# A change to a kernel

A Trainium2 kernel in raw Bass. Each change is traced through the code before it is run; then its result is given, and at the end why.

## The inputs

From the reference program:

~~~python
D_MODEL = 1024
BATCH = 1
SEQ = 256
DEPTH = 1
CHUNK = 64
MIX_WIDTH = D_MODEL
ATT_WIDTH = D_MODEL // 2
HD = 64
N_Q = ATT_WIDTH // HD
N_KV = 2
GROUP = N_Q // N_KV
ML_WIDTH = MIX_WIDTH - ATT_WIDTH
ML_H = 4
ML_D = ML_WIDTH // ML_H
CONV_W = 4
ROPE_THETA = 10000.0
ATT_Q_W = N_Q * HD
ATT_KV_W = N_KV * HD
IN_SIZES = (ATT_Q_W, ATT_KV_W, ATT_KV_W, ML_WIDTH, ML_WIDTH, ML_WIDTH, ML_WIDTH, ML_H, ML_H)
IN_WIDTH = ATT_Q_W + 2 * ATT_KV_W + 4 * ML_WIDTH + 2 * ML_H
N_MEM = 256
MEM_HEADS = 4
MEM_HD = D_MODEL // MEM_HEADS
N_EXPERTS = 32
TOP_K = 4
D_FF = D_MODEL
SWIGLU_LIMIT = 7.0
SWIGLU_ALPHA = 1.702
MOE_BLOCK = 256
DEEPNORM_ALPHA = (2.0 * DEPTH) ** 0.25
DEEPNORM_BETA = (8.0 * DEPTH) ** -0.25
LN_EPS = 1e-5
kernel_name = 'hybrid_swa_mlstm_moe_encoder_layer'
_drawn_inputs = setup_inputs
def setup_inputs(seed: int = 0) -> dict:
    key = jax.random.key(seed)
    ks = iter(jax.random.split(key, 32))
    nrm = lambda shape: jax.random.normal(next(ks), shape, jnp.float32)
    L = DEPTH
    beta = DEEPNORM_BETA
    col_scale = np.concatenate([
        np.ones(ATT_Q_W + ATT_KV_W), np.full(ATT_KV_W, beta),
        np.ones(2 * ML_WIDTH), np.full(ML_WIDTH, beta), np.ones(ML_WIDTH + 2 * ML_H)]).astype(np.float32)
    return {
        'x': nrm((BATCH, SEQ, D_MODEL)),
        'mem': nrm((BATCH, N_MEM, D_MODEL)),
        'w_in': nrm((L, D_MODEL, IN_WIDTH)) * (D_MODEL ** -0.5) * jnp.asarray(col_scale),
        'conv_w': nrm((L, CONV_W, 2 * ML_WIDTH)) * (CONV_W ** -0.5),
        'conv_b': 0.02 * nrm((L, 2 * ML_WIDTH)),
        'attn_sinks': 0.5 * nrm((L, N_Q)),
        'b_igate': 0.1 * nrm((L, ML_H)),
        'b_fgate': jnp.linspace(3.0, 6.0, ML_H)[None, :] + 0.1 * nrm((L, ML_H)),
        'mlstm_norm_w': 1.0 + 0.02 * nrm((L, ML_WIDTH)),
        'w_out': nrm((L, MIX_WIDTH, D_MODEL)) * (MIX_WIDTH ** -0.5) * beta,
        'ln1_g': 1.0 + 0.02 * nrm((L, D_MODEL)),
        'ln1_b': 0.02 * nrm((L, D_MODEL)),
        'w_cq': nrm((L, D_MODEL, D_MODEL)) * (D_MODEL ** -0.5),
        'w_ck': nrm((L, D_MODEL, D_MODEL)) * (D_MODEL ** -0.5),
        'w_cv': nrm((L, D_MODEL, D_MODEL)) * (D_MODEL ** -0.5) * beta,
        'w_co': nrm((L, D_MODEL, D_MODEL)) * (D_MODEL ** -0.5) * beta,
        'ln2_g': 1.0 + 0.02 * nrm((L, D_MODEL)),
        'ln2_b': 0.02 * nrm((L, D_MODEL)),
        'w_router': nrm((L, D_MODEL, N_EXPERTS)) * (D_MODEL ** -0.5),
        'b_router': 0.01 * nrm((L, N_EXPERTS)),
        'w_gu': nrm((L, N_EXPERTS, D_MODEL, 2 * D_FF)) * (D_MODEL ** -0.5) * beta,
        'b_gu': 0.02 * nrm((L, N_EXPERTS, 2 * D_FF)),
        'w_down': nrm((L, N_EXPERTS, D_FF, D_MODEL)) * (D_FF ** -0.5) * beta,
        'b_down': 0.02 * nrm((L, N_EXPERTS, D_MODEL)),
        'ln3_g': 1.0 + 0.02 * nrm((L, D_MODEL)),
        'ln3_b': 0.02 * nrm((L, D_MODEL)),
    }
def setup_inputs(seed=0):
    import zlib
    import numpy as np
    out = dict(_drawn_inputs(seed))
    spreads = {}
    factors = {'conv_b': 8.0,
     'attn_sinks': 56.068,
     'b_igate': 64.0,
     'mlstm_norm_w': 23.522,
     'b_router': 7.414,
     'b_gu': 8.0,
     'b_down': 6.277,
     'ln3_g': 8.03,
     'ln3_b': 7.986}
    for name, (base, spread) in spreads.items():
        noise = np.random.default_rng([zlib.crc32(name.encode()), seed]).standard_normal(out[name].shape)
        drawn = base * np.exp(spread * noise) if base else spread * noise
        out[name] = __import__('jax').numpy.asarray(drawn.astype(out[name].dtype))
    for name, factor in factors.items():
        out[name] = (out[name] * factor).astype(out[name].dtype)
    return out
~~~

## The kernel

This version passes the check below. Parts that the changes do not touch are left out, as marked.

~~~python
from contextlib import ExitStack
import concourse.bass as bass
from concourse import mybir
F32 = mybir.dt.float32
BF16 = mybir.dt.bfloat16
I32 = mybir.dt.int32
U32 = mybir.dt.uint32
ALU = mybir.AluOpType
ACT = mybir.ActivationFunctionType
AX_X = mybir.AxisListType.X
P = 128
D = 1024
SEQ = 256
TT = SEQ // P
KT = D // P
CHUNK = 64
NCHUNK = SEQ // CHUNK
HD = 64
# ... lines 19 to 25 left out
MEM_H = 4
MEM_HD = D // MEM_H
N_EXP = 32
# ... lines 29 to 32 left out
DEEPNORM_ALPHA = 2.0 ** 0.25
LN_EPS = 1e-5
BIG = 1.0e30
C_AQ, C_AK, C_AV, C_MQ, C_MK, C_MV, C_MO, C_GATE = 0, 512, 640, 768, 1280, 1792, 2304, 2816
# ... lines 37 to 48 stand in the diff
def front_slot(piece):
    n = PIECES.index(piece)
    return n % FRONT_SLOTS, n // FRONT_SLOTS + 1
def layer_program(nc, x, xT, memT, w_in, conv_p, early, early_par, late, w_out, ln_p, w_cq, w_ck, w_cv, w_co,
                  w_router, b_router, w_gu, b_gu, w_down, b_down, out):
    with ExitStack() as ctx:
        def sb(name, shape, dt=F32):
# ... lines 56 to 69 stand in the diff
        late_c = sb("late_c", [P, L_W])
        ones = sb("ones", [P, P])
        router_w = sb("router_w", [P, KT, N_EXP])
        brow = sb("brow", [P, N_EXP])
        convp = sb("convp", [P, 8, CONV_W + 1])
        gate_w = sb("gate_w", [P, KT, 8])
# ... lines 76 to 82 stand in the diff
        mqT = qbuf[:, 1024:2048].rearrange("p (m t) -> p m t", m=4)
        hm = qbuf[:, 1024:2048].rearrange("p (t h d) -> p t h d", t=TT, h=ML_H)
# ... lines 85 to 94 stand in the diff
        diag = S6[:, 2048:3072].rearrange("p (t h s) -> p t h s", t=TT, h=ML_H)
        qrot = S6[:, 3072:4096].rearrange("p (m t) -> p m t", m=4)
        mkT = S7[:, 0:1024].rearrange("p (m t) -> p m t", m=4)
        mv1 = S7[:, 1024:2056].rearrange("p (t h d) -> p t h d", t=TT, h=ML_H)
        sigo = S7[:, 2056:3080].rearrange("p (t n) -> p t n", t=TT)
# ... lines 100 to 105 left out
        ident = late_c[:, L_ID:L_ID + P]
        strict = late_c[:, L_STRICT:L_STRICT + P]
        iota = late_c[:, L_IOTA:L_IOTA + SLOTS]
        e_rows = late_c[0:N_EXP, L_ROWS:L_ROWS + 2 * P].rearrange("p (i m) -> p i m", i=2)
        e_both = late_c[0:N_EXP, L_ESTRICT:L_ESTRICT + 2 * N_EXP]
        bgu_raw = memK[:].rearrange("p k t -> p (k t)")
        bgu_rest = memV[:].rearrange("p k t -> p (k t)")
        m0 = memT_sb[:].rearrange("p k t -> p (k t)")
# ... lines 114 to 120 stand in the diff
        hotg = m0[:, 1664:1920].rearrange("p (t f s) -> p t f s", t=TT, f=2)
        gcl = k0[:, 0:512]
        ucl = k0[:, 512:1024]
# ... lines 124 to 128 left out
        bdown = ebuf[0:N_EXP, 0:D]
        gT = ebuf[0:N_EXP, 1024:1024 + SEQ].rearrange("p (t n) -> p t n", t=TT)
# ... lines 131 to 143 left out
        first = qbuf[:, 841:842]
# ... lines 145 to 149 left out
        npass_i = qbuf[:, 920:952].bitcast(I32)
        cum_i = qbuf[:, 952:984].bitcast(I32)
# ... lines 152 to 170 left out
        lst = sm[:, 220:244].rearrange("p (t c s) -> p t c s", t=TT, c=2)
        lag = sm[:, 244:248].rearrange("p (t s) -> p t s", t=TT)
        lrs = sm[:, 248:250]
        cmax = sm[:, 250:258]
        csum = sm[:, 258:266]
        lnt = sm[:, 266:282]
        nwt = sm[:, 282:298]
        epsc = sm[:, 298:299]
        slot_landed = [sem(f"slot_landed{i}") for i in range(RING)]
        mixer_done = sem("mixer_done")
        x_landed, xT_landed, memT_landed = sem("x_landed"), sem("xT_landed"), sem("memT_landed")
        early_landed, par_landed, late_landed = sem("early_landed"), sem("par_landed"), sem("late_landed")
        conv_landed, gatew_landed, bgu_landed = sem("conv_landed"), sem("gatew_landed"), sem("bgu_landed")
        router_landed, ln_landed, bdown_landed = sem("router_landed"), sem("ln_landed"), sem("bdown_landed")
        zero_done = sem("zero_done")
        pair_ready = [sem("pair_ready0"), sem("pair_ready1")]
        gates_ready, cum_ready, logf_ready = sem("gates_ready"), sem("cum_ready"), sem("logf_ready")
        exp1, ln1s = sem("exp1"), sem("ln1s")
        diag_ready, crow_ready, mdiag_ready, mrow_ready = sem("diag_ready"), sem("crow_ready"), sem("mdiag_ready"), sem("mrow_ready")
        decay_ready, sraw_ready, wts_ready, num_ready = sem("decay_ready"), sem("sraw_ready"), sem("wts_ready"), sem("num_ready")
        sig_ready, qk_ready = sem("sig_ready"), sem("qk_ready")
        fm_ready, dmin_ready, hvar_ready, hln_ready, hm_ready = sem("fm_ready"), sem("dmin_ready"), sem("hvar_ready"), sem("hln_ready"), sem("hm_ready")
        rope_ready = sem("rope_ready")
        sco_ready, sco_read, pmax_ready, pexp_ready, prob_ready = sem("sco_ready"), sem("sco_read"), sem("pmax_ready"), sem("pexp_ready"), sem("prob_ready")
        pT_ready, pT_read = sem("pT_ready"), sem("pT_read")
        hmT_ready = sem("hmT_ready")
        var_ready, lnlog_ready, rstd_ready, normed = sem("var_ready"), sem("lnlog_ready"), sem("rstd_ready"), sem("normed")
        cs_ready, cmax_ready, cexp_ready, cprob_ready, cpT_ready, cpT_read = (sem("cs_ready"), sem("cmax_ready"), sem("cexp_ready"),
                                                                           sem("cprob_ready"), sem("cpT_ready"), sem("cpT_read"))
        bgu_split = sem("bgu_split")
        logit_ready, rmax_ready, rexp_ready, sel_ready, rank_ready = sem("logit_ready"), sem("rmax_ready"), sem("rexp_ready"), sem("sel_ready"), sem("rank_ready")
        npass_ready, base_ready, gT_ready, gT_read, tables_ready = sem("npass_ready"), sem("base_ready"), sem("gT_ready"), sem("gT_read"), sem("tables_ready")
        chunk_used = [sem(f"chunk_used{c}") for c in range(EXP_CHUNKS)]
# ... lines 204 to 210 stand in the diff
        stored, final_ready = sem("stored"), sem("final_ready")
# ... lines 212 to 228 stand in the diff
        def unit_banks(u):
            p_ = PAIR_COUNT[u][0]
# ... lines 231 to 236 stand in the diff
        @block.sync
        def _(sp):
            sp.dma_start(gate_w[:], columns(w_in, C_GATE, 8)).then_inc(gatew_landed, 16)
# ... lines 240 to 246 stand in the diff
                if n == 3:
                    sp.dma_start(memT_sb[:], memT.rearrange("(k p) t -> p k t", p=P)).then_inc(memT_landed, 16)
            def load_chunk(e, c, n):
# ... lines 250 to 282 stand in the diff
            sp.wait_ge(stored, 16 * TT)
        @block.gpsimd
        def _(pool):
            steps_done = [0]
            def link(ins):
                steps_done[0] += 1
                ins.then_inc(pool_step, 1)
                pool.wait_ge(pool_step, steps_done[0])
# ... lines 291 to 296 left out
            nc.gpsimd.dma_start(res[:], x.rearrange("(t p) n -> p t n", p=P)).then_inc(x_landed, 16)
            pool.wait_ge(zero_done, 1)
            for i in range(3):
                nc.gpsimd.dma_start(bgu_raw[N_EXP * i:N_EXP * (i + 1), :], b_gu).then_inc(bgu_landed, 16)
            nc.gpsimd.dma_start(router_w[:], w_router.rearrange("(k p) n -> p k n", p=P)).then_inc(router_landed, 16)
            nc.gpsimd.dma_start(brow[:], b_router.rearrange("(o n) -> o n", o=1).to_broadcast([P, N_EXP])).then_inc(router_landed, 16)
# ... lines 303 to 319 left out
        def _(pe):
            mm = nc.tensor.matmul
            def open_unit(u):
                i = UNITS.index(u)
                if i > 1:
                    wait_taken(pe, UNITS[i - 2])
                return unit_banks(u)
            def close_unit(u, ins):
                ins.then_inc(pair_ready[PAIR_COUNT[u][0]], 1)
            def landed(piece):
                s, n = front_slot(piece)
                pe.wait_ge(slot_landed[s], 16 * n)
                return slot_view(s, SOURCE[piece][2])
            def project_T(u, rhs):
                banks = open_unit(u)
# ... lines 335 to 342 left out
            def project(u, lhs):
                banks = open_unit(u)
                w = landed(u)
                for t in range(TT):
                    for k in range(KT):
                        ins = mm(banks[t][:], lhs[:, k, t * P:(t + 1) * P], w[:, k, :], start=k == 0, stop=k == KT - 1)
                close_unit(u, ins)
# ... lines 350 to 450 left out
            close_unit("pv", ins)
            wait_taken(pe, "hmT")
            wait_taken(pe, "pv")
            project("wo0", tT)
# ... lines 455 to 469 stand in the diff
            project_T("cq1", tT)
            for u in ("cq0", "cq1", "ck0", "ck1"):
                wait_taken(pe, u)
            for h in range(MEM_H):
# ... lines 474 to 484 left out
            wait_taken(pe, "cv0")
            wait_taken(pe, "cv1")
            for i, u in enumerate(("oT0", "oT1")):
                b = open_unit(u)
                for q in range(4):
                    m = 4 * i + q
                    pe.wait_ge(cpT_read, m // 2 + 1)
                    for k in range(2):
                        ins = mm(b[q // 2][:, (q % 2) * 256:(q % 2) * 256 + 256], memV[:, k, m * P:(m + 1) * P], cPT[:, k, m // 2, :],
                                 start=k == 0, stop=k == 1)
# ... lines 495 to 508 stand in the diff
            pe.wait_ge(sel_ready, 1)
            mm(psum[4][:, 0:32], strict, selm[:, 0, :], start=True, stop=True)
            mm(psum[4][:, 32:64], ones[:], selm[:, 0, :], start=True, stop=False)
# ... lines 512 to 518 left out
            mm(psum[4][:, 193:194], e_rows[:, 1], npass[0:N_EXP], start=True, stop=True).then_inc(base_ready, 1)
            for t in range(TT):
                ins = nc.tensor.transpose(psum[5][0:N_EXP, t * P:(t + 1) * P], gfull[:, t, :], ident)
            ins.then_inc(gT_ready, 1)
            pe.wait_ge(gT_read, 1)
            pe.wait_ge(bdown_landed, 16)
# ... lines 525 to 531 stand in the diff
                        ins = mm(psum[6][64 * half:64 * half + 64, :], hot[:, t, :], res[:, t, 512 * half:512 * half + 512],
                                 start=t == 0, stop=t == 1, skip_group_check=True)
                ins.then_inc(gath_done, 1)
            def transpose_gathered():
                for c in range(4):
                    ins = nc.tensor.transpose(psum[5][:, c * P:(c + 1) * P], xrows[:, c * P:(c + 1) * P], ident)
                ins.then_inc(xgT_done, 1)
            def scatter(end=False):
                for t in range(TT):
# ... lines 541 to 548 stand in the diff
            pe.wait_ge(xrows_ready, 1)
            transpose_gathered()
            pe.wait_ge(bgu_split, 1)
# ... lines 552 to 554 left out
            def expert_pass(it, u):
                j = pe.snap(passes, min_val=0, max_val=MAX_PASSES)
                def chunk(c):
                    n = u * EXP_CHUNKS + c
# ... lines 559 to 565 stand in the diff
                sel = osel.to_broadcast([P, SLOTS])
                for b in range(2):
                    for half in range(2):
                        mm(psum[4 + b][64 * half:64 * half + 64, :], sel, bgu3[:, (2 * b + half) * 512:(2 * b + half + 1) * 512],
                           start=True, stop=False, skip_group_check=True)
                for c in range(4):
# ... lines 572 to 578 left out
                    ins.then_inc(chunk_used[c], 1)
                pe.wait_ge(y0_ready, j + 1)
                pe.wait_ge(y1_ready, j + 1)
# ... lines 582 to 587 left out
                for c in range(4):
                    ins = nc.tensor.transpose(psum[4][:, c * P:(c + 1) * P], act[:, c * P:(c + 1) * P], ident)
# ... lines 590 to 616 stand in the diff
            scatter(end=True)
        @block.scalar
        def _(act_e):
            steps_done = [0]
            af = nc.scalar.activation
            def link(ins):
                steps_done[0] += 1
                ins.then_inc(act_step, 1)
                act_e.wait_ge(act_step, steps_done[0])
            act_e.dma_start(early_c[:, E_PAR:E_W], early_par.rearrange("(o n) -> o n", o=1).to_broadcast([P, E_W - E_PAR])).then_inc(par_landed, 16)
            act_e.dma_start(early_c[:, 0:E_PAR], early).then_inc(early_landed, 16)
            act_e.dma_start(convp[:], conv_p).then_inc(conv_landed, 16)
            act_e.dma_start(late_c[:], late).then_inc(late_landed, 16)
            EXP_LN = "natural_log_exp_and_others"
            nc.scalar.preload_act_table_set(EXP_LN)
            act_e.wait_ge(exp1, 1)
            link(af(gneg, gneg, ACT.Exp))
            af(gln, gneg, ACT.Ln, bias=1.0).then_inc(ln1s, 1)
            wait_taken(act_e, "mq")
            af(sigq[:, 0:4], mqT, ACT.Sigmoid).then_inc(sig_ready, 1)
            wait_taken(act_e, "mk")
            af(sigq[:, 4:8], mkT, ACT.Sigmoid).then_inc(sig_ready, 1)
            wait_unit(act_e, "mo")
            for t in range(TT):
                af(sigo[:, t, :], unit_banks("mo")[t][:], ACT.Sigmoid).then_inc(taken["mo"], 1)
            act_e.wait_ge(mrow_ready, 1)
# ... lines 643 to 649 left out
            for t in range(TT):
                af(mv1[:, t, :, 0:P], unit_banks("mv")[t][:].rearrange("p (h d) -> p h d", h=ML_H), ACT.Copy).then_inc(taken["mv"], 1)
            wait_unit(act_e, "akav")
            af(av, unit_banks("akav")[1][:].rearrange("p (c d) -> p c d", c=NCHUNK), ACT.Copy).then_inc(taken["akav"], 1)
            def take_T(u, dst, which=(0, 1)):
                wait_unit(act_e, u)
                for i in which:
                    af(dst[:, 2 * i:2 * i + 2, :], unit_banks(u)[i][:].rearrange("p (m t) -> p m t", m=2), ACT.Copy).then_inc(taken[u], 1)
            take_T("aq", aqT)
            act_e.wait_ge(bgu_split, 1)
            take_T("ck0", memK[:, 0:4])
            for t in range(TT):
                act_e.wait_ge(sco_ready, t + 1)
                for i in range(2):
                    af(prob[:, t, 4 * i:4 * i + 4, :], psum[4 + 2 * t + i][:].rearrange("p (h k) -> p h k", h=4), ACT.Copy,
                       scale=float(HD) ** -0.5).then_inc(sco_read, 1)
            act_e.wait_ge(hvar_ready, 1)
            link(af(lnt[:, 0:8], hag[:, :, 1], ACT.Ln, bias=epsc))
            af(hrs, lnt[:, 0:8], ACT.Exp, scale=-0.5).then_inc(hln_ready, 1)
            take_T("ck1", memK[:, 4:8])
            for t in range(TT):
                act_e.wait_ge(pmax_ready, t + 1)
                af(prob[:, t], prob[:, t], ACT.Exp).then_inc(pexp_ready, 1)
                af(asnk[:, t], asnk[:, t], ACT.Exp).then_inc(pexp_ready, 1)
            for t in range(TT):
                act_e.wait_ge(pT_ready, t + 1)
                for i in range(2):
                    af(probT[:, t, 4 * i:4 * i + 4, :], psum[4 + 2 * t + i][:].rearrange("p (h q) -> p h q", h=4), ACT.Copy).then_inc(pT_read, 1)
            take_T("pv", tT[:, 0:4])
            def take_rows(u, i):
# ... lines 680 to 698 stand in the diff
                act_e.wait_ge(cmax_ready, h + 1)
                for t in range(TT):
                    j = h * TT + t
                    af(cP[:, h, t, :], psum[4 + h][:, t * N_MEM:(t + 1) * N_MEM], ACT.Exp, bias=cmax[:, j:j + 1], scale=float(MEM_HD) ** -0.5,
                       accum_out=csum[:, j:j + 1]).then_inc(cexp_ready, 1)
            for h in range(MEM_H):
                act_e.wait_ge(cpT_ready, h + 1)
# ... lines 706 to 713 stand in the diff
            act_e.wait_ge(gT_ready, 1)
            af(gT, psum[5][0:N_EXP, 0:SEQ].rearrange("p (t n) -> p t n", t=TT), ACT.Copy).then_inc(gT_read, 1)
            act_e.wait_ge(gath_done, 1)
            af(xrows, psum[6][:], ACT.Copy).then_inc(xrows_ready, 1)
            act_e.wait_ge(xgT_done, 1)
            af(m0[:, 0:512], psum[5][:], ACT.Copy).then_inc(xg_ready, 1)
            act_e.wait_ge(tables_ready, 1)
            total = act_e.value_load(cum_i[0:1, N_EXP - 1:N_EXP], min_val=1, max_val=MAX_PASSES)
            nc.scalar.preload_act_table(ACT.Sigmoid)
            with act_e.Fori(0, total) as j:
                act_e.wait_ge(gcl_ready, j + 1)
                af(sgm, gcl, ACT.Sigmoid, scale=SWIGLU_ALPHA).then_inc(sgm_ready, 1)
                act_e.wait_ge(scT_done, j + 1)
                af(scatT, psum[7][:, 0:SEQ], ACT.Copy).then_inc(scT_ready, 1)
                act_e.wait_ge(gath_done, j + 2)
                af(xrows, psum[6][:], ACT.Copy).then_inc(xrows_ready, 1)
                act_e.wait_ge(xgT_done, j + 2)
                af(m0[:, 0:512], psum[5][:], ACT.Copy).then_inc(xg_ready, 1)
# ... lines 732 to 738 stand in the diff
            v = nc.vector
            def link(ins):
                steps_done[0] += 1
                ins.then_inc(dve_step, 1)
                dve.wait_ge(dve_step, steps_done[0])
# ... lines 744 to 752 left out
            v.scalar_tensor_tensor(out=logf, in0=gi[:, :, 4:8], scalar=0.0, in1=gln, op0=ALU.min, op1=ALU.subtract).then_inc(logf_ready, 1)
            def conv(u, dst, m0):
                dve.wait_ge(conv_landed, 16)
                wait_unit(dve, u)
                src = [unit_banks(u)[m // 2][:, (m % 2) * 256:(m % 2) * 256 + 256] for m in range(4)]
                base = steps_done[0]
                for back in range(CONV_W):
                    for m in range(4):
                        tap = convp[:, m0 + m, CONV_W - 1 - back:CONV_W - back]
                        if back:
                            dve.wait_ge(dve_step, base + 4 * (back - 1) + m + 1)
# ... lines 764 to 838 left out
            def newton(y, var, n, tmp):
                link(v.tensor_tensor(tmp, y, y, ALU.mult))
                link(v.scalar_tensor_tensor(out=tmp, in0=var, scalar=epsc, in1=tmp, op0=ALU.add, op1=ALU.mult))
                link(v.tensor_scalar(tmp, tmp, -0.5, 1.5, ALU.mult, ALU.add))
                return v.tensor_tensor(y, y, tmp, ALU.mult)
            def window_softmax(t):
# ... lines 845 to 850 left out
                v.tensor_tensor(prob[:, t], prob[:, t], bc(amax[:, t].rearrange("p (h o) -> p h o", o=1), [P, N_Q, P]), ALU.subtract).then_inc(pmax_ready, 1)
# ... lines 852 to 857 left out
            for t in range(TT):
                hv = hm[:, t].rearrange("p h d -> p (h d)")
                v.tensor_tensor(hv, hv, sigo[:, t, :], ALU.mult).then_inc(hm_ready, 1)
            window_softmax(1)
            for t in range(TT):
# ... lines 863 to 866 left out
                v.tensor_tensor(prob[:, t], prob[:, t], bc(asum[:, t].rearrange("p (h o) -> p h o", o=1), [P, N_Q, P]), ALU.mult).then_inc(prob_ready, 1)
            wait_unit(dve, "hmT")
            for i in range(2):
# ... lines 870 to 906 stand in the diff
                link(v.reduce_max(cmax[:, j:j + 2], psum[4 + h][:].rearrange("p (t m) -> p t m", t=TT), AX_X))
                v.tensor_scalar(cmax[:, j:j + 2], cmax[:, j:j + 2], -float(MEM_HD) ** -0.5, None, ALU.mult).then_inc(cmax_ready, 1)
            for h in range(MEM_H):
                dve.wait_ge(cexp_ready, TT * (h + 1))
# ... lines 911 to 922 stand in the diff
            dve.wait_ge(router_landed, 32)
            wait_unit(dve, "logit")
            v.tensor_tensor(logits, unit_banks("logit")[0][:, 0:TT * N_EXP].rearrange("p (t e) -> p t e", t=TT),
                            bc(brow[:].rearrange("p (o e) -> p o e", o=1), [P, TT, N_EXP]), ALU.add).then_inc(taken["logit"], 1)
            wait_taken(dve, "logit")
# ... lines 928 to 930 left out
            v.tensor_scalar(rmax, top8[:, :, 0], -1.0, None, ALU.mult).then_inc(rmax_ready, 1)
# ... lines 932 to 976 left out
            def mark_gates(chain):
# ... lines 978 to 982 left out
                v.scalar_tensor_tensor(out=osel, in0=last, scalar=0.0, in1=began, op0=ALU.is_gt, op1=ALU.mult).then_inc(hotg_ready, 1)
# ... lines 984 to 988 left out
            v.memset(nwt[:, 14:15], 0.0).then_inc(aT_ready, 1)
# ... lines 990 to 992 left out
            with dve.Fori(0, total) as j:
                count = [0]
                def chain(ins):
                    count[0] += 1
                    ins.then_inc(dve_step, 1)
                    dve.wait_ge(dve_step, j * STEPS + (loop_base + count[0]))
                dve.wait_ge(gath_done, j + 1)
                mark_tokens(chain)
                dve.wait_ge(chunk_used[3], j + 1)
# ... lines 1002 to 1004 left out
                chain(v.tensor_tensor(sgm, sgm, gcl, ALU.mult))
                v.scalar_tensor_tensor(out=act, in0=ucl, scalar=1.0, in1=sgm, op0=ALU.add, op1=ALU.mult).then_inc(act_ready, 1)
                dve.wait_ge(aT_done, j + 1)
# ... lines 1008 to 1029 stand in the diff
    inv = (f(1.0) / (f(10000.0) ** (np.arange(0, HD, 2, dtype=f) / f(HD)))).astype(f)
    ang = np.arange(SEQ, dtype=f)[:, None] * inv[None, :]
    ang = np.concatenate([ang, ang], axis=-1).T
# ... lines 1033 to 1053 left out
    late[:N_EXP, L_ROWS:L_ROWS + P] = e[:, None] < np.tile(e, 4)[None, :]
    late[:N_EXP, L_ROWS + P:L_ROWS + 2 * P] = e[:, None] <= np.tile(e, 4)[None, :]
# ... lines 1056 to 1084 left out
~~~

## The check

Each version is built for the chip and then run in the instruction-level simulator with its race detector on. The run must end, and the outputs must be finite and agree with the reference within bounds. A version can fail by a data race, a semaphore race, a deadlock, NaN or inf, wrong values, a read of memory that it has not written, or a refusal by the build. The simulator fills memory that was never written with NaN and refuses most reads of bytes that still belong to an earlier tile.

## Change 1, to the kernel above

~~~diff
--- before.py
+++ after.py
@@ -37,12 +37,13 @@
 SLOTS = 64
 MAX_PASSES = N_EXP + (SEQ * TOP_K) // (SLOTS + 1)
 EXP_CHUNKS = 6
-UNROLL = 4
+UNROLL = 3
+LOOPS = N_EXP // UNROLL
 SLOT = 4096
-RING = 8
+RING = 9
 FRONT_SLOTS = 6
 PIECES = ["mq", "mk", "mo", "mv", "akav", "aq", "ck0", "ck1", "wo0", "wo1", "cv0", "cv1", "cq0", "cq1", "co0", "co1"]
-RING_ORDER = [6, 7, 4, 5, 0, 1, 2, 3]
+RING_ORDER = [6, 7, 4, 5, 0, 1, 2, 3, 8]
 E_TRI, E_ROT, E_COS, E_SIN, E_NEG, E_POS, E_PAR = 0, 128, 256, 512, 768, 896, 1024
 E_W = 1024 + 8 + 8 + ML_W
 L_ID, L_STRICT, L_IOTA, L_ESTRICT, L_EINCL, L_ROWS, L_W = 0, 128, 256, 320, 352, 384, 640
@@ -56,14 +57,16 @@
             return ctx.enter_context(nc.sbuf_tensor(name, shape, dt))
         def sem(name):
             return ctx.enter_context(nc.semaphore(name))
-        ring = sb("ring", [P, RING, SLOT])
-        xT_sb = sb("xT_sb", [P, KT * (CHUNK + SEQ)])
+        X_W = KT * (CHUNK + SEQ)
+        ring = sb("ring", [P, (RING - 1) * SLOT + X_W + 2048])
+        xT_sb = ring[:, (RING - 1) * SLOT:(RING - 1) * SLOT + X_W]
+        ebuf = ring[:, (RING - 1) * SLOT + X_W:]
+        XROWS = RING * SLOT - ((RING - 1) * SLOT + X_W)
         res = sb("res", [P, TT, D])
         memT_sb = sb("memT_sb", [P, KT, N_MEM])
         memK = sb("memK", [P, KT, N_MEM])
         memV = sb("memV", [P, 2, D])
         qbuf = sb("qbuf", [P, 2048])
-        ebuf = sb("ebuf", [P, 2048])
         akT = sb("akT", [P, CHUNK + SEQ])
         akrot = sb("akrot", [P, SEQ])
         lnp = sb("lnp", [P, 2048])
@@ -76,7 +79,9 @@
         bgu3 = sb("bgu3", [P, 2 * D_FF], BF16)
         sm = sb("sm", [P, 400])
         psum = [ctx.enter_context(nc.psum_tensor(f"bank{i}", [P, 512], F32)) for i in range(8)]
-        xT_pad = xT_sb[:].rearrange("p (k t) -> p k t", k=KT)
+        def slot_words(i):
+            return ring[:, i * SLOT:(i + 1) * SLOT]
+        xT_pad = xT_sb.rearrange("p (k t) -> p k t", k=KT)
         xk = xT_pad[:, :, CHUNK:]
         tT = xT_sb[:, 0:KT * SEQ].rearrange("p (k t) -> p k t", k=KT)
         aqT = qbuf[:, 0:1024].rearrange("p (m t) -> p m t", m=4)
@@ -85,10 +90,10 @@
         cqT = qbuf[:].rearrange("p (m t) -> p m t", m=8)
         decay = ebuf[:, 0:1536].rearrange("p (b h t) -> p b h t", b=3, h=ML_H)
         av = ebuf[:, 1536:2048].rearrange("p (c d) -> p c d", c=4)
-        cPT = ebuf[:].rearrange("p (m h t) -> p m h t", m=2, h=MEM_H)
+        cPT = ebuf.rearrange("p (m h t) -> p m h t", m=2, h=MEM_H)
         cP = memT_sb[:].rearrange("p k t -> p (k t)").rearrange("p (h t m) -> p h t m", h=MEM_H, t=TT)
-        S6 = ring[:, 6, :]
-        S7 = ring[:, 7, :]
+        S6 = slot_words(6)
+        S7 = slot_words(7)
         sigq = S6[:, 0:2048].rearrange("p (m t) -> p m t", m=8)
         prob = S6[:, 0:2048].rearrange("p (t h k) -> p t h k", t=TT, h=N_Q)
         probT = S6[:, 2048:4096].rearrange("p (t h q) -> p t h q", t=TT, h=N_Q)
@@ -114,7 +119,7 @@
         k0 = memK[:].rearrange("p k t -> p (k t)")
         v0 = memV[:].rearrange("p k t -> p (k t)")
         xg = m0[:, 0:512].rearrange("p (c h s) -> p h c s", c=4, h=2)
-        xrows = ebuf[:, 1536:2048]
+        xrows = ebuf[:, XROWS:XROWS + 512]
         eq = m0[:, 512:1024].rearrange("p (t k s) -> p t k s", t=TT, k=TOP_K)
         gq = m0[:, 1024:1536].rearrange("p (t k s) -> p t k s", t=TT, k=TOP_K)
         hot = m0[:, 1536:1664].rearrange("p (t s) -> p t s", t=TT)
@@ -204,7 +209,7 @@
         hot_ready, hotg_ready, gath_done, xg_ready = sem("hot_ready"), sem("hotg_ready"), sem("gath_done"), sem("xg_ready")
         h_ready, gcl_ready, sgm_ready, act_ready = sem("h_ready"), sem("gcl_ready"), sem("sgm_ready"), sem("act_ready")
         scT_done, scT_ready, aT_done, aT_ready = sem("scT_done"), sem("scT_ready"), sem("aT_done"), sem("aT_ready")
-        y1_done, y0_ready, y1_ready, scattered = sem("y1_done"), sem("y0_ready"), sem("y1_ready"), sem("scattered")
+        sums_open, y0_ready, y1_ready, scattered = sem("sums_open"), sem("y0_ready"), sem("y1_ready"), sem("scattered")
         xrows_ready, xgT_done = sem("xrows_ready"), sem("xgT_done")
         num_read, sum_ready, tail_step = sem("num_read"), sem("sum_ready"), sem("tail_step")
         dve_step, act_step, pool_step = sem("dve_step"), sem("act_step"), sem("pool_step")
@@ -212,17 +217,17 @@
         def columns(w, c0, n):
             return w[:, c0:c0 + n].rearrange("(k p) n -> p k n", p=P)
         def slot_view(s, n):
-            return ring[:, s, 0:KT * n].rearrange("p (k n) -> p k n", k=KT)
+            return slot_words(s)[:, 0:KT * n].rearrange("p (k n) -> p k n", k=KT)
         SOURCE = {"mq": (w_in, C_MQ, 512), "mk": (w_in, C_MK, 512), "mo": (w_in, C_MO, 512), "mv": (w_in, C_MV, 512),
                   "akav": (w_in, C_AK, 256), "aq": (w_in, C_AQ, 512)}
         for nm, w in (("ck", w_ck), ("wo", w_out), ("cv", w_cv), ("cq", w_cq), ("co", w_co)):
             for i in range(2):
                 SOURCE[f"{nm}{i}"] = (w, 512 * i, 512)
         gu_rows = w_gu.rearrange("e (c j p) n -> e c p j n", p=P, j=2)
-        down_rows = w_down.rearrange("e (c j p) n -> e c p j n", p=P, j=4)
+        down_cols = w_down.rearrange("e (k p) (c n) -> e c p k n", p=P, c=2)
         front_loads = [len(range(s, len(PIECES), FRONT_SLOTS)) if s < FRONT_SLOTS else 0 for s in range(RING)]
         UNITS = ["mq", "mk", "mo", "mv", "akav", "aq", "rotq", "rotk", "ck0", "ck1", "hmT", "pv", "wo0", "wo1",
-                 "cv0", "cv1", "x1T0", "x1T1", "cq0", "cq1", "oT0", "oT1", "co0", "co1", "x2T0", "x2T1", "logit"]
+                 "cv0", "cv1", "x1T0", "x1T1", "cq0", "cq1", "oT0", "oT1", "co_t0", "co_t1", "x2T0", "x2T1", "logit"]
         PAIR_COUNT = {u: (i % 2, i // 2 + 1) for i, u in enumerate(UNITS)}
         TAKES = {u: {"mq": 4, "mk": 4, "rotk": 1, "logit": 1}.get(u, 2) for u in UNITS}
         taken = {u: sem(f"taken_{u}") for u in UNITS}
@@ -231,6 +236,8 @@
             return psum[2 * p_], psum[2 * p_ + 1]
         def wait_unit(eng, u):
             eng.wait_ge(pair_ready[PAIR_COUNT[u][0]], PAIR_COUNT[u][1])
+        def wait_piece_used(eng, piece):
+            wait_unit(eng, "co_t1" if piece in ("co0", "co1") else piece)
         def wait_taken(eng, u):
             eng.wait_ge(taken[u], TAKES[u])
         block = ctx.enter_context(nc.Block())
@@ -240,7 +247,7 @@
             sp.dma_start(xk, xT.rearrange("(k p) t -> p k t", p=P)).then_inc(xT_landed, 16)
             for n, piece in enumerate(PIECES):
                 if n >= FRONT_SLOTS:
-                    wait_unit(sp, PIECES[n - FRONT_SLOTS])
+                    wait_piece_used(sp, PIECES[n - FRONT_SLOTS])
                 w, c0, width = SOURCE[piece]
                 s, _ = front_slot(piece)
                 sp.dma_start(slot_view(s, width), columns(w, c0, width)).then_inc(slot_landed[s], 16)
@@ -250,33 +257,38 @@
                 s = RING_ORDER[n % RING]
                 if c < 4:
                     src = gu_rows[e, c] if isinstance(e, int) else gu_rows[bass.ds(e, 1), c].rearrange("o p j n -> (o p) j n")
-                    dst = ring[:, s, :].rearrange("p (j n) -> p j n", j=2)
+                    dst = slot_words(s).rearrange("p (j n) -> p j n", j=2)
                 else:
-                    src = down_rows[e, c - 4] if isinstance(e, int) else down_rows[bass.ds(e, 1), c - 4].rearrange("o p j n -> (o p) j n")
-                    dst = ring[:, s, :].rearrange("p (j n) -> p j n", j=4)
+                    src = down_cols[e, 5 - c] if isinstance(e, int) else down_cols[bass.ds(e, 1), 5 - c].rearrange("o p k n -> (o p) k n")
+                    dst = slot_words(s).rearrange("p (k n) -> p k n", k=KT)
                 sp.dma_start(dst, src).then_inc(slot_landed[s], 16)
             for n in range(UNROLL * EXP_CHUNKS):
                 s = RING_ORDER[n % RING]
                 e, c = divmod(n, EXP_CHUNKS)
                 if n < RING:
-                    if s >= FRONT_SLOTS:
+                    if s < FRONT_SLOTS:
+                        wait_piece_used(sp, PIECES[max(i for i in range(len(PIECES)) if i % FRONT_SLOTS == s)])
+                    elif s < RING - 1:
                         sp.wait_ge(mixer_done, 1)
                     else:
-                        wait_unit(sp, PIECES[max(i for i in range(len(PIECES)) if i % FRONT_SLOTS == s)])
+                        sp.wait_ge(sums_open, 1)
                 else:
                     if n == RING:
                         sp.wait_ge(tables_ready, 1)
                     pe_, pc_ = divmod(n - RING, EXP_CHUNKS)
                     sp.wait_ge(chunk_used[pc_], sp.value_load(cum_i[0:1, pe_:pe_ + 1], min_val=1, max_val=MAX_PASSES))
                 load_chunk(e, c, n)
-            with sp.Fori(1, N_EXP // UNROLL) as it:
-                for n in range(UNROLL * EXP_CHUNKS):
-                    u, c = divmod(n, EXP_CHUNKS)
-                    back = n + UNROLL * EXP_CHUNKS - RING
-                    pu, pc_ = divmod(back, EXP_CHUNKS)
-                    sp.wait_ge(chunk_used[pc_], sp.value_load(cum_i[0:1, bass.ds(it * UNROLL + (pu - UNROLL), 1)],
-                                                              min_val=1, max_val=MAX_PASSES))
-                    load_chunk(it * UNROLL + u, c, n)
+            def load_later(e0, chunks):
+                before = [divmod(n + UNROLL * EXP_CHUNKS - RING, EXP_CHUNKS) for n in range(chunks)]
+                passes_till = {pu: sp.value_load(cum_i[0:1, bass.ds(e0 + (pu - UNROLL), 1)], min_val=1, max_val=MAX_PASSES)
+                               for pu in sorted({pu for pu, _ in before})}
+                for n, (pu, pc_) in enumerate(before):
+                    sp.wait_ge(chunk_used[pc_], passes_till[pu])
+                    sp.nop(nofuse=True)
+                    load_chunk(e0 + n // EXP_CHUNKS, n % EXP_CHUNKS, n)
+            with sp.Fori(1, LOOPS) as it:
+                load_later(it * UNROLL, UNROLL * EXP_CHUNKS)
+            load_later(LOOPS * UNROLL, (N_EXP % UNROLL) * EXP_CHUNKS)
             for t in range(TT):
                 sp.wait_ge(final_ready, t + 1)
                 sp.dma_start(out[t * P:(t + 1) * P, :], res[:, t, :]).then_inc(stored, 16)
@@ -455,15 +467,14 @@
             project("wo1", tT)
             project("cv0", memT_sb)
             project("cv1", memT_sb)
-            def transpose_rows(u0, u1, done):
-                for t in range(TT):
-                    pe.wait_ge(normed, done + t + 1)
-                    u = (u0, u1)[t]
-                    b = open_unit(u)
-                    for k in range(KT):
-                        ins = nc.tensor.transpose(b[k // 4][:, (k % 4) * P:(k % 4) * P + P], res[:, t, k * P:(k + 1) * P], ident)
-                    close_unit(u, ins)
-            transpose_rows("x1T0", "x1T1", 0)
+            def transpose_rows(u, t, done):
+                pe.wait_ge(normed, done + t + 1)
+                b = open_unit(u)
+                for k in range(KT):
+                    ins = nc.tensor.transpose(b[k // 4][:, (k % 4) * P:(k % 4) * P + P], res[:, t, k * P:(k + 1) * P], ident)
+                close_unit(u, ins)
+            transpose_rows("x1T0", 0, 0)
+            transpose_rows("x1T1", 1, 0)
             wait_taken(pe, "x1T0")
             wait_taken(pe, "x1T1")
             project_T("cq0", tT)
@@ -495,14 +506,19 @@
                 close_unit(u, ins)
             wait_taken(pe, "oT0")
             wait_taken(pe, "oT1")
-            project("co0", tT)
-            project("co1", tT)
-            transpose_rows("x2T0", "x2T1", TT)
-            wait_taken(pe, "x2T0")
-            wait_taken(pe, "x2T1")
+            w_halves = [landed("co0"), landed("co1")]
+            for t in range(TT):
+                banks = open_unit(f"co_t{t}")
+                for i in range(2):
+                    for k in range(KT):
+                        ins = mm(banks[i][:], tT[:, k, t * P:(t + 1) * P], w_halves[i][:, k, :], start=k == 0, stop=k == KT - 1)
+                close_unit(f"co_t{t}", ins)
             pe.wait_ge(router_landed, 32)
-            b = open_unit("logit")
-            for t in range(TT):
+            for t in range(TT):
+                transpose_rows(f"x2T{t}", t, TT)
+                wait_taken(pe, f"x2T{t}")
+                if t == 0:
+                    b = open_unit("logit")
                 for k in range(KT):
                     ins = mm(b[0][:, t * N_EXP:(t + 1) * N_EXP], tT[:, k, t * P:(t + 1) * P], router_w[:, k, :], start=k == 0, stop=k == KT - 1)
             close_unit("logit", ins)
@@ -525,7 +541,8 @@
             wait_taken(pe, "logit")
             for t in range(TT):
                 for d in range(2):
-                    mm(psum[2 * t + d][:], gT[:, t, :], bdown[:, d * 512:(d + 1) * 512], start=True, stop=False, skip_group_check=True)
+                    ins = mm(psum[2 * t + d][:], gT[:, t, :], bdown[:, d * 512:(d + 1) * 512], start=True, stop=False, skip_group_check=True)
+            ins.then_inc(sums_open, 1)
             def gather():
                 for t in range(TT):
                     for half in range(2):
@@ -541,8 +558,8 @@
                     for d in range(2):
                         ins = mm(psum[2 * t + d][:], scatT[:, t * P:(t + 1) * P], ysb[:, d * 512:(d + 1) * 512], start=False, stop=end,
                                  skip_group_check=True)
-                if end:
-                    ins.then_inc(scattered, 1)
+                        if end:
+                            ins.then_inc(scattered, 1)
             pe.wait_ge(hot_ready, 1)
             gather()
             pe.wait_ge(gT_read, 1)
@@ -559,7 +576,7 @@
                     s = RING_ORDER[n % RING]
                     turn = n // RING + 1
                     pe.wait_ge(slot_landed[s], it * (16 * UNROLL * EXP_CHUNKS // RING) + 16 * (front_loads[s] + turn))
-                    return ring[:, s, :]
+                    return slot_words(s)
                 pe.wait_ge(aT_ready, j + 1)
                 pe.wait_ge(hotg_ready, j + 1)
                 pe.wait_ge(xg_ready, j + 1)
@@ -590,27 +607,28 @@
                 ins.then_inc(aT_done, 1)
                 pe.wait_ge(hot_ready, j + 2)
                 gather()
-                wd = [chunk(4).rearrange("p (j n) -> p j n", j=4), chunk(5).rearrange("p (j n) -> p j n", j=4)]
                 pe.wait_ge(aT_ready, j + 2)
                 pe.wait_ge(scT_ready, j + 2)
                 for d in (1, 0):
+                    wd = chunk(5 - d).rearrange("p (k n) -> p k n", k=KT)
                     if d == 0:
                         pe.wait_ge(xrows_ready, j + 2)
                         transpose_gathered()
                     for c in range(4):
                         for half in range(2):
                             ins = mm(psum[6 + d][64 * half:64 * half + 64, :], actT[:, c * P + half * 64:c * P + half * 64 + 64],
-                                     wd[half][:, c, d * 512:(d + 1) * 512], start=c == 0, stop=c == 3, skip_group_check=True)
-                            if d == 0 and c == 3:
-                                ins.then_inc(chunk_used[4 + half], 1)
-                    if d == 1:
-                        ins.then_inc(y1_done, 1)
+                                     wd[:, 4 * half + c, :], start=c == 0, stop=c == 3, skip_group_check=True)
+                    ins.then_inc(chunk_used[5 - d], 1)
                 pe.reg_add(passes, passes, 1)
-            with pe.Fori(0, N_EXP // UNROLL) as it:
+            def all_passes(it, u):
+                n_passes = pe.value_load(npass_i[0:1, bass.ds(it * UNROLL + u, 1)], min_val=1, max_val=SEQ // SLOTS)
+                with pe.Fori(0, n_passes):
+                    expert_pass(it, u)
+            with pe.Fori(0, LOOPS) as it:
                 for u in range(UNROLL):
-                    n_passes = pe.value_load(npass_i[0:1, bass.ds(it * UNROLL + u, 1)], min_val=1, max_val=SEQ // SLOTS)
-                    with pe.Fori(0, n_passes):
-                        expert_pass(it, u)
+                    all_passes(it, u)
+            for u in range(N_EXP % UNROLL):
+                all_passes(LOOPS, u)
             total = pe.snap(passes, min_val=1, max_val=MAX_PASSES)
             pe.wait_ge(y0_ready, total + 1)
             pe.wait_ge(y1_ready, total + 1)
@@ -680,19 +698,20 @@
                 wait_unit(act_e, u)
                 for t in range(TT):
                     af(memV[:, t, 512 * i:512 * i + 512], unit_banks(u)[t][:], ACT.Copy).then_inc(taken[u], 1)
-            def rstd(first):
-                for t in range(TT):
-                    act_e.wait_ge(var_ready, first + t + 1)
-                    link(af(lnt[:, 8 + t:9 + t], lag[:, t, 1:2], ACT.Ln, bias=epsc))
-                    af(lrs[:, t:t + 1], lnt[:, 8 + t:9 + t], ACT.Exp, scale=-0.5).then_inc(lnlog_ready, 1)
-            def take_transposed(u0, u1):
-                for t, u in enumerate((u0, u1)):
-                    wait_unit(act_e, u)
-                    af(tT[:, 4:8, t * P:(t + 1) * P], unit_banks(u)[1][:].rearrange("p (k t) -> p k t", k=4), ACT.Copy).then_inc(taken[u], 1)
-            rstd(0)
+            def rstd(first, t):
+                act_e.wait_ge(var_ready, first + t + 1)
+                link(af(lnt[:, 8 + t:9 + t], lag[:, t, 1:2], ACT.Ln, bias=epsc))
+                af(lrs[:, t:t + 1], lnt[:, 8 + t:9 + t], ACT.Exp, scale=-0.5).then_inc(lnlog_ready, 1)
+            def take_transposed(u, t, halves):
+                wait_unit(act_e, u)
+                for i in halves:
+                    af(tT[:, 4 * i:4 * i + 4, t * P:(t + 1) * P], unit_banks(u)[i][:].rearrange("p (k t) -> p k t", k=4), ACT.Copy).then_inc(taken[u], 1)
+            rstd(0, 0)
+            rstd(0, 1)
             take_rows("cv0", 0)
             take_rows("cv1", 1)
-            take_transposed("x1T0", "x1T1")
+            take_transposed("x1T0", 0, (1,))
+            take_transposed("x1T1", 1, (1,))
             take_T("cq0", cqT[:, 0:4])
             take_T("cq1", cqT[:, 4:8])
             for h in range(MEM_H):
@@ -706,8 +725,10 @@
                 af(cPT[:, :, h, :], psum[4 + h][:].rearrange("p (m t) -> p m t", m=2), ACT.Copy).then_inc(cpT_read, 1)
             take_T("oT0", tT[:, 0:4])
             take_T("oT1", tT[:, 4:8])
-            rstd(TT)
-            take_transposed("x2T0", "x2T1")
+            rstd(TT, 0)
+            take_transposed("x2T0", 0, (0, 1))
+            rstd(TT, 1)
+            take_transposed("x2T1", 1, (1,))
             act_e.wait_ge(rmax_ready, 1)
             for t in range(TT):
                 af(eg[:, t, :], top8[:, t, 0:TOP_K], ACT.Exp, bias=rmax[:, t:t + 1], accum_out=rsum[:, t:t + 1]).then_inc(rexp_ready, 1)
@@ -732,7 +753,8 @@
                 act_e.wait_ge(chunk_used[5], j + 1)
                 af(ysb[:, 0:512], psum[6][:], ACT.Copy).then_inc(y0_ready, 1)
             nc.scalar.preload_act_table_set(EXP_LN)
-            rstd(2 * TT)
+            rstd(2 * TT, 0)
+            rstd(2 * TT, 1)
         @block.vector
         def _(dve):
             steps_done = [0]
@@ -870,37 +892,38 @@
                 v.tensor_copy(tT[:, 4 + 2 * i:6 + 2 * i, :], unit_banks("hmT")[i][:].rearrange("p (m t) -> p m t", m=2)).then_inc(taken["hmT"], 1)
             wait_unit(dve, "pv")
             v.memset(nwt[:, 15:16], 0.0).then_inc(mixer_done, 1)
-            def normalise(first, count, ready):
-                for t in range(TT):
-                    for i in range(2):
-                        ins = v.bn_stats(lst[:, t, i, :], res[:, t, 512 * i:512 * i + 512])
-                    link(ins)
-                    v.bn_aggr(lag[:, t, :], lst[:, t].rearrange("p c s -> p (c s)")).then_inc(var_ready, 1)
-                dve.wait_ge(ln_landed, 16 * count)
-                for t in range(TT):
-                    dve.wait_ge(var_ready, first + t + 1)
-                    link(v.scalar_tensor_tensor(out=res[:, t, :], in0=res[:, t, :], scalar=lag[:, t, 0:1], in1=lnp[:, 0:D], op0=ALU.subtract, op1=ALU.mult))
-                    dve.wait_ge(lnlog_ready, first + t + 1)
-                    link(newton(lrs[:, t:t + 1], lag[:, t, 1:2], 1, nwt[:, 8 + t:9 + t]))
-                    v.scalar_tensor_tensor(out=res[:, t, :], in0=res[:, t, :], scalar=lrs[:, t:t + 1], in1=lnp[:, D:2 * D], op0=ALU.mult,
-                                           op1=ALU.add).then_inc(ready, 1)
-            def add_residual(u, i):
+            def statistics(t):
+                for i in range(2):
+                    ins = v.bn_stats(lst[:, t, i, :], res[:, t, 512 * i:512 * i + 512])
+                link(ins)
+                v.bn_aggr(lag[:, t, :], lst[:, t].rearrange("p c s -> p (c s)")).then_inc(var_ready, 1)
+            def normalise(t, first, ready):
+                dve.wait_ge(ln_landed, 16 * (first // TT + 1))
+                dve.wait_ge(var_ready, first + t + 1)
+                link(v.scalar_tensor_tensor(out=res[:, t, :], in0=res[:, t, :], scalar=lag[:, t, 0:1], in1=lnp[:, 0:D], op0=ALU.subtract, op1=ALU.mult))
+                dve.wait_ge(lnlog_ready, first + t + 1)
+                link(newton(lrs[:, t:t + 1], lag[:, t, 1:2], 1, nwt[:, 8 + t:9 + t]))
+                v.scalar_tensor_tensor(out=res[:, t, :], in0=res[:, t, :], scalar=lrs[:, t:t + 1], in1=lnp[:, D:2 * D], op0=ALU.mult,
+                                       op1=ALU.add).then_inc(ready, 1)
+            def add_to_residual(t, i, bank):
+                c = slice(512 * i, 512 * i + 512)
+                return v.scalar_tensor_tensor(out=res[:, t, c], in0=res[:, t, c], scalar=DEEPNORM_ALPHA, in1=bank[:], op0=ALU.mult, op1=ALU.add)
+            def take_transposed(u, t):
+                wait_unit(dve, u)
+                v.tensor_copy(tT[:, 0:4, t * P:(t + 1) * P], unit_banks(u)[0][:].rearrange("p (k t) -> p k t", k=4)).then_inc(taken[u], 1)
+            dve.wait_ge(x_landed, 16)
+            for i, u in enumerate(("wo0", "wo1")):
                 wait_unit(dve, u)
                 for t in range(TT):
-                    c = slice(512 * i, 512 * i + 512)
-                    v.scalar_tensor_tensor(out=res[:, t, c], in0=res[:, t, c], scalar=DEEPNORM_ALPHA, in1=unit_banks(u)[t][:], op0=ALU.mult,
-                                           op1=ALU.add).then_inc(taken[u], 1)
-            def take_transposed(u0, u1):
-                for t, u in enumerate((u0, u1)):
-                    wait_unit(dve, u)
-                    v.tensor_copy(tT[:, 0:4, t * P:(t + 1) * P], unit_banks(u)[0][:].rearrange("p (k t) -> p k t", k=4)).then_inc(taken[u], 1)
-            dve.wait_ge(x_landed, 16)
-            add_residual("wo0", 0)
-            add_residual("wo1", 1)
+                    add_to_residual(t, i, unit_banks(u)[t]).then_inc(taken[u], 1)
             wait_taken(dve, "wo0")
             wait_taken(dve, "wo1")
-            normalise(0, 1, normed)
-            take_transposed("x1T0", "x1T1")
+            for t in range(TT):
+                statistics(t)
+            for t in range(TT):
+                normalise(t, 0, normed)
+            take_transposed("x1T0", 0)
+            take_transposed("x1T1", 1)
             for h in range(MEM_H):
                 dve.wait_ge(cs_ready, h + 1)
                 j = h * TT
@@ -911,12 +934,15 @@
                 j = h * TT
                 link(v.reciprocal(csum[:, j:j + 2], csum[:, j:j + 2]))
                 v.tensor_tensor(cP[:, h], cP[:, h], bc(csum[:, j:j + 2].rearrange("p (t o) -> p t o", o=1), [P, TT, N_MEM]), ALU.mult).then_inc(cprob_ready, 1)
-            add_residual("co0", 0)
-            add_residual("co1", 1)
-            wait_taken(dve, "co0")
-            wait_taken(dve, "co1")
-            normalise(TT, 2, normed)
-            take_transposed("x2T0", "x2T1")
+            for t in range(TT):
+                u = f"co_t{t}"
+                wait_unit(dve, u)
+                for i in range(2):
+                    add_to_residual(t, i, unit_banks(u)[i]).then_inc(taken[u], 1)
+                wait_taken(dve, u)
+                statistics(t)
+                normalise(t, TT, normed)
+            take_transposed("x2T1", 1)
             v.memset(ysb[:, 0:512], 0.0).then_inc(y0_ready, 1)
             v.memset(ysb[:, 512:1024], 0.0).then_inc(y1_ready, 1)
             v.memset(scatT, 0.0).then_inc(scT_ready, 1)
@@ -1008,22 +1034,22 @@
                 v.tensor_copy(actT, psum[4][:]).then_inc(aT_ready, 1)
                 dve.wait_ge(scT_done, j + 1)
                 mark_gates(chain)
-                dve.wait_ge(y1_done, j + 1)
+                dve.wait_ge(chunk_used[4], j + 1)
                 v.tensor_copy(ysb[:, 512:1024], psum[7][:]).then_inc(y1_ready, 1)
                 assert count[0] == STEPS
-            dve.wait_ge(scattered, 1)
-            for t in range(TT):
-                for d in range(2):
-                    c = slice(512 * d, 512 * d + 512)
-                    v.scalar_tensor_tensor(out=res[:, t, c], in0=res[:, t, c], scalar=DEEPNORM_ALPHA, in1=psum[2 * t + d][:], op0=ALU.mult,
-                                           op1=ALU.add).then_inc(sum_ready, 1)
-            dve.wait_ge(sum_ready, 4)
             tail = [0]
             def link(ins):
                 tail[0] += 1
                 ins.then_inc(tail_step, 1)
                 dve.wait_ge(tail_step, tail[0])
-            normalise(2 * TT, 3, final_ready)
+            for t in range(TT):
+                for i in range(2):
+                    dve.wait_ge(scattered, 2 * t + i + 1)
+                    add_to_residual(t, i, psum[2 * t + i]).then_inc(sum_ready, 1)
+                dve.wait_ge(sum_ready, 2 * t + 2)
+                statistics(t)
+            for t in range(TT):
+                normalise(t, 2 * TT, final_ready)
 def tables():
     import numpy as np
     f = np.float32
~~~

### Trace

1. The diff, in order.
 - Constants: UNROLL 3, LOOPS 10, RING 9, slot 8 appended to RING_ORDER.
 - `ring` becomes one flat tensor; `xT_sb`, `ebuf` and `xrows` become views of it.
 - `slot_words` replaces `ring[:, s, :]`.
 - `y1_done` is replaced by `sums_open`. `down_rows` becomes `down_cols`. Units `co0/co1` become `co_t0/co_t1`, with `wait_piece_used`.
 - SP: new waits on the first nine chunks; `load_later` in a loop and once for the remainder.
 - PE: `transpose_rows` per t, the co units by token half, logits interleaved, `sums_open`, `scattered` four times, down projection by column half, remainder passes.
 - ACT: `rstd` and `take_transposed` per t.
 - DVE: `statistics` and `normalise` split, interleaved co phase, `chunk_used[4]`, tail by bank.

2. Layout. X_W = 8*(64+256) = 2560 words. `ring` is 8*4096+2560+2048 = 37376 words. Previously 32768+2560+2048 gave the same sum, so no space is added. `xT_sb` is 32768..35328 and `ebuf` is 35328..37376. Slot 8 is 32768..36864. XROWS = 36864-35328 = 1536, so `xrows` is 36864..37376, just past slot 8. Slot 8 does cover all of `xT_sb` and `ebuf[0:1536]`, including `bdown` (0:1024) and `gT` (1024:1280).

3. Can the first load of slot 8 land on live bytes? It is n=8, and takes `sp.wait_ge(sums_open, 1)`. That increment sits on the last matmul that reads `gT` and `bdown`. The Trainium skill's TensorE page says that MATMULs complete in program order, so every earlier read of `tT`, `cPT` and `av` is finished too. The writers of those bytes are ordered as well: PE waited `gT_read` and `bdown_landed` before those matmuls, and the tT copies before the logits. DVE's and ACT's `decay` work precedes mixer results that PE consumed. The in-loop views `ysb`, `scatT`, `act` and `actT` have their definitions left out; no printed line puts them in slot 8.

4. Can `sums_open` deadlock SP? `bdown` comes from another queue, as `bdown_landed` is absent from SP's program, and `gT` comes from ACT. PE does not need an expert chunk before that increment. Slots 6,7 wait `mixer_done`; 4,5,0,1 wait cv0, cv1, cq0, cq1; slots 2,3 hold co0 and co1 and wait `co_t1`, after which both are read. This is free of a cycle.

5. Ring counts. 18 chunks over 9 slots is two turns, and PE's wait is `it*32 + 16*(front_loads[s]+turn)`. At it=0, n=8: slot 8, front 0, value 16. At it=5, n=0: slot 6, 160+16 = 176, its eleventh load. Remainder it=10, u=1, c=5: n=11, slot 4, turn 2, front 2: 320+64 = 384. Slot 4 gets 2 front loads, 20 loads through it=9 and 2 in the remainder, 24*16 = 384. Equal.

6. Reuse waits. The preamble n=9..17 waits on chunks 0..8, with `cum_i[0]` or `cum_i[1]`. In `load_later`, n=0 gives back 9 = (1,3), index e0-2: chunk 6*e0-9 is indeed chunk 3 of expert e0-2. n=17 gives 26 = (4,2), index e0+1. At it=1 the lowest index is 1. The remainder at e0=30 uses pu 1..3, indices 28, 29, 30, and loads experts 30 and 31. Could a load wait on an expert that needs that load? The reused expert's last chunk is at most g-9+5 = g-4, already issued. The values stay constant after `tables_ready`, so loading them early in each iteration is the same read. The nop adds no increment.

7. Down weights. `"e (k p) (c n) -> e c p k n"`, c=2, gives [128,8,512], 4096 words. Chunk 4 fetches columns half 1 and chunk 5 half 0; PE uses `chunk(5 - d)` with d=1 first. Old row block (half, c) is new k = 4*half+c. The symbolic form collapses o into p as the gate weights do. Shapes and values agree.

8. Uses of the down chunks. `chunk_used[4]` rises on the last matmul into bank 7, where `y1_done` rose; DVE then copies bank 7. `chunk_used[5]` rises on the last into bank 6, and ACT waits j+1. Once each per pass, so SP's cumulative counts match. Bank 7 is written after `scT_ready` j+2, bank 6 after `xrows_ready` j+2.

9. Co phase. Unit indices: co_t0 22, co_t1 23, x2T0 24, x2T1 25, logit 26. co_t0 uses banks 0,1 after oT0 is taken; co_t1 banks 2,3 after oT1. DVE adds twice, waits `taken` 2, computes statistics (var_ready 3) and normalises. ACT `rstd(TT, 0)` waits 3 and gives lnlog_ready 3, then normed reaches 3. PE finishes co_t1 without needing that, then transposes x2T0 at normed 3, with co_t0 taken. ACT takes both halves: 2, matching TAKES. DVE need not take x2T0, so it proceeds to co_t1 and var_ready 4, which ACT meets after x2T0. No circular wait appears.

10. Is `tT` overwritten under a reader? x2T0's transposes follow co_t1's matmuls on PE, so its copies come after all co reads. Logit t=0 reads columns 0:128 while x2T1's copies write 128:256: disjoint. Logit bank 0 is written after both x2T0 readers finished; x2T1 uses banks 2,3 with co_t1 taken. The second `start` in bank 0 comes after the t=0 group is complete, so cleared bits cost nothing, under the PSUM page of the Trainium skill.

11. DVE hazards. `wait_taken` separates the adds from bn_stats, `var_ready` the aggregate from its use, and `link` the newton steps. `lag[:, t]` is rewritten only after `lnlog_ready` of the previous round. ln_landed thresholds are 16, 32, 48 from first 0, 2, 4. The pool's lnp reload waits are left out; `normed` still totals 2 then 4, each value after all earlier ones.

12. Tail. `scattered` rises on each of four matmuls, order (0,0),(0,1),(1,0),(1,1). DVE waits 2t+i+1 and reads bank 2t+i, while PE writes only later banks: no collision. Gather's reads of `res` precede on PE. sum_ready 2 and 4 precede the statistics. The redefined `link` sits before `statistics`, so `tail_step` counts run from 1. Final var_ready 5,6 match ACT's two calls.

13. Nothing found fails. The riskiest new access is SP's DMA into slot 8 over `xT_sb`, `bdown` and `gT`; `ins.then_inc(sums_open, 1)` with SP's wait closes it. What remains is views in left-out lines. The forecast is that the version passes.

Verdict before the run: it passes the check (chance of passing: 86 in 100).

### Result

The version passed the check.

## Why change 1 passed

A near version deadlocked:

~~~text
DeadlockException: Deadlock detected!
simulate(): machine quiescent with 12 timeline(s) still parked — deadlock:
  The program has branches, so an instruction said to be still to come may never run.
  Core 0: DVE is stuck at I-2547 (TensorScalarPtr, kernel.py:910): scattered (Sem196) is 2 and must be >= 3. Everything found on this core that adds to it has run; PE I-1872 (Matmult, kernel.py:559) is the last in program order.
[cut]
~~~

From that version to this one:

~~~diff
--- before.py
+++ after.py
@@ -559,6 +559,6 @@
                         ins = mm(psum[2 * t + d][:], scatT[:, t * P:(t + 1) * P], ysb[:, d * 512:(d + 1) * 512], start=False, stop=end,
                                  skip_group_check=True)
-                    if end:
-                        ins.then_inc(scattered, 1)
+                        if end:
+                            ins.then_inc(scattered, 1)
             pe.wait_ge(hot_ready, 1)
             gather()
~~~

The tail is where this change could most easily have broken. One `dve.wait_ge(scattered, 1)` became a wait per bank, `dve.wait_ge(scattered, 2 * t + i + 1)`, which asks for 1, 2, 3 and 4. The increment must therefore fire four times. It does because `if end:` with `ins.then_inc(scattered, 1)` stands inside `for d in range(2)`, and `scatter(end=True)` runs once.

Each value follows the last write to the bank it releases: banks 0, 1, 2, 3 in the order (0,0), (0,1), (1,0), (1,1). The Trainium skill's TensorE page says MATMULs complete in program order. DVE therefore reads bank `2 * t + i` while PE can only be writing later banks.

In the near version the same two lines stood one level out, so the increment fired once per `t`, two in all. The message shows this: `scattered (Sem196) is 2 and must be >= 3`, with everything that adds to it already run. The wait for 3 belongs to t=1, i=0.

The rule, from the code and the message, is that a wait's threshold must not exceed the total of increments that can reach the semaphore. The near run pins the count only. The simulator pass settles nothing about the chip.

The trace in hindsight. Step 12 decided it: four increments in the order (0,0), (0,1), (1,0), (1,1) against waits of `2t+i+1`. Recounting gives 37376 words in `ring`, slot 8 at 32768 to 36864, 24 loads of slot 4 for a final threshold of 384, and reuse indices 28, 29 and 30 in the remainder.

Step 3 rested on left-out definitions of `ysb`, `scatT`, `act` and `actT`, and step 11 on the left-out reload of `lnp`. The pass found no fault in either on the simulated run. It also supports step 4's and step 9's findings that no cycle of waits exists. The step 13 choice of slot 8 as the riskiest access is sound, though the near run exercises the `scattered` count instead.

To carry over. When one wait on a semaphore is split into a wait per bank, count the increments at their actual loop depth, check that the total reaches the highest threshold, and check that each increment follows the last write to the bank it releases.
